# A change to a kernel

A Trainium2 kernel in raw Bass. Each change is traced through the code before it is run; then its result is given, and at the end why.

## The inputs

From the reference program:

~~~python
D_MODEL = 1024
BATCH = 1
SEQ = 512
DEPTH = 1
N_HEADS = 16
N_KV_HEADS = 2
GROUP = N_HEADS // N_KV_HEADS
HEAD_DIM = 64
WINDOW = 128
BLOCK = 128
ATTN_SCALE = 1.0 / math.sqrt(HEAD_DIM)
NEG_INF = -1e30
POOL_WINDOWS = (2, 4, 8, 16)
N_POOL_GROUPS = len(POOL_WINDOWS)
POOL_GROUP = 128
POOL_W = N_POOL_GROUPS * POOL_GROUP
Q_W = N_HEADS * HEAD_DIM
KV_W = N_KV_HEADS * HEAD_DIM
IN_W = Q_W + 2 * KV_W + POOL_W + 2 * D_MODEL
SPLITS = (Q_W, Q_W + KV_W, Q_W + 2 * KV_W, Q_W + 2 * KV_W + POOL_W, Q_W + 2 * KV_W + POOL_W + D_MODEL)
PEER_HEADS = 8
N_KEYS = 128
N_EXPERTS = N_KEYS * N_KEYS
D_KEY = 256
D_HALF = D_KEY // 2
PEER_TOPK = 16
PEER_CHUNK = 128
EPS = 1e-5
MIX_WIDTH = D_MODEL
RWKV_WIDTH = MIX_WIDTH // 2
RWKV_HEAD_DIM = 64
RWKV_HEADS = RWKV_WIDTH // RWKV_HEAD_DIM
RWKV_DECAY_LORA = 64
RWKV_AAA_LORA = 64
RWKV_GATE_LORA = 128
RWKV_GN_EPS = 64e-5
GLA_WIDTH = MIX_WIDTH - RWKV_WIDTH
GLA_HEADS = 4
GLA_DV = GLA_WIDTH // GLA_HEADS
GLA_DK = GLA_DV // 2
def setup_inputs(seed=0):
    out = dict(first_inputs(seed))
    for name, value in second_inputs(seed + 1).items():
        if name != "x":
            out[name + "_2"] = value
    return out
def setup_inputs(seed=0):
    import zlib
    import numpy as np
    out = dict(_drawn_inputs(seed))
    spreads = {}
    factors = {'attn_sinks': 7.405, 'rwkv_ln_b_2': 6.218, 'gla_a_up_2': 3.82, 'ple_gate_b_2': 8.0}
    for name, (base, spread) in spreads.items():
        noise = np.random.default_rng([zlib.crc32(name.encode()), seed]).standard_normal(out[name].shape)
        drawn = base * np.exp(spread * noise) if base else spread * noise
        out[name] = __import__('jax').numpy.asarray(drawn.astype(out[name].dtype))
    for name, factor in factors.items():
        out[name] = (out[name] * factor).astype(out[name].dtype)
    return out
~~~

## The kernel

This version passes the check below. Parts that the changes do not touch are left out, as marked.

~~~python
from contextlib import ExitStack
import numpy as np
import concourse.bass as bass
from concourse import mybir
F32 = mybir.dt.float32
F32R = mybir.dt.float32r
U32 = mybir.dt.uint32
ALU = mybir.AluOpType
ACT = mybir.ActivationFunctionType
AXX = mybir.AxisListType.X
P = 128
T = 512
D = 1024
DC = D // P
BANK = 4
# ... lines 16 to 18 left out
NH, NKV, HD = 16, 2, 64
# ... lines 20 to 32 left out
C = 64
NCH = T // C
RC = 4
GP = 2
FFC = 2816 // P
class Count:
    def __init__(self, sem, base=0, per=0, i=0):
        self.sem, self.start, self.n, self.per, self.i = sem, base, 0, per, i
    def inc(self, ins):
        ins.then_inc(self.sem, 1)
        self.n += 1
    def at(self):
        return self.start + self.n + (self.i * self.per if self.per else 0)
    def wait(self, eng):
        eng.wait_ge(self.sem, self.at())
class Dense:
    def __init__(self, ctx, nc, ps, weights):
        def sem(name):
            return ctx.enter_context(nc.semaphore(name))
        self.raw = ctx.enter_context(nc.sbuf_tensor("weights_raw", [P, RAW, D], F32))
        self.hi = ctx.enter_context(nc.sbuf_tensor("weights_high", [P, SPLIT, D], F32R))
        self.lo = ctx.enter_context(nc.sbuf_tensor("weights_low", [P, SPLIT, D], F32R))
        self.weights, self.total = weights, weights.shape[0]
        self.acc = [ps[:, k, :] for k in range(BANK)]
        self.loaded = [sem(f"weights_loaded{k}") for k in range(RAW)]
        self.high, self.split, self.used = sem("weights_high_done"), sem("weights_split"), sem("weights_used")
        self.free = [sem(f"accumulator_read{k}") for k in range(BANK)]
        self.slots = 0
        self.units = 0
# ... lines 62 to 82 left out
class Cursor:
    def __init__(self, dense):
        self.d, self.slots, self.units = dense, dense.slots, dense.units
# ... lines 86 to 121 left out
        at = (self.slots + j) % SPLIT
# ... lines 123 to 155 left out
        u, at = self.units + s, (self.slots + s) % SPLIT
# ... lines 157 to 180 left out
class Norm:
    def __init__(self, ctx, nc, ps, mean, eps):
        def sem(n):
            return ctx.enter_context(nc.semaphore(n))
        self.sq, self.sum, self.rstd_ok, self.full, self.high, self.low = (sem(n) for n in (
            "norm_squares", "norm_summed", "norm_rstd", "norm_scaled", "norm_high", "norm_low"))
        self.squared, self.added, self.reduced = ([sem(f"{n}{w}") for w in range(2)] for n in (
            "norm_chunk_squared", "norm_chunk_added", "norm_total_reduced"))
        self.rstd = ctx.enter_context(nc.sbuf_tensor("norm_rstd_tile", [P, T], F32))
        self.tmp = ctx.enter_context(nc.sbuf_tensor("norm_tmp", [P, 2, T], F32))
        self.total = ctx.enter_context(nc.sbuf_tensor("norm_totals", [P, 2, T], F32))
        self.ps, self.mean, self.eps = ps, mean, eps
        self.n, self.r, self.splits, self.uses = 0, 0, 0, [0, 0]
    def square(self, act, k, src):
        at = self.n + k
# ... lines 196 to 201 left out
        at = self.n + k
# ... lines 203 to 206 left out
    def chunk_square(self, act, w, c, src, scale=1.0):
        if c == 0:
# ... lines 209 to 211 left out
            dst = self.total[:, w, :]
        else:
            if c > 1:
                act.wait_ge(self.added[w], (DC - 1) * self.uses[w] + c - 1)
            dst = self.tmp[:, w, :]
        act.activation(dst, src, ACT.Square, scale=scale).then_inc(self.squared[w], 1)
# ... lines 218 to 229 left out
    def root(self, act, eps, bank, nth=0):
# ... lines 231 to 239 left out
        at = DC * self.splits
# ... lines 241 to 307 left out
    where, at = {}, 0
# ... lines 309 to 311 left out
    return where, np.ascontiguousarray(np.concatenate([v for _, v in parts], 1))
# ... lines 313 to 345 left out
    where, at = {}, 0
# ... lines 347 to 349 left out
    return where, np.ascontiguousarray(np.concatenate([v for _, v in parts], 1).astype(np.float32))
class Kernel:
    def __init__(self, nc):
        self.nc, self.spent = nc, []
    def semaphore(self, name):
        self.spent.append(self.nc.alloc_semaphore(name))
        return self.spent[-1]
# ... lines 357 to 360 left out
def first_mixer(nc, k, dram):
    dense, norm, par, h, ps, consts = k.dense, k.norm, k.par, k.h, k.ps, k.consts
    with ExitStack() as ctx:
        def sb(name, shape, dt=F32):
            return ctx.enter_context(nc.sbuf_tensor(name, shape, dt))
        sem = k.semaphore
# ... lines 367 to 461 left out
        norm.close(squares=DC, roots=1, splits=1)
# ... lines 463 to 472 left out
        with nc.Block() as block:
# ... lines 474 to 486 left out
            def _(act):
# ... lines 488 to 490 left out
                def gate(x, m):
# ... lines 492 to 558 left out
        norm.close(totals=(1, 0))
        dense.close(20, 3 * DC)
def attention(nc, k, q, keys, vals, masks, zp, yp, xn, ga, gp):
# ... lines 562 to 565 left out
    with ExitStack() as ctx:
        def sb(name, shape, dt=F32):
            return ctx.enter_context(nc.sbuf_tensor(name, shape, dt))
        sem = k.semaphore
# ... lines 570 to 590 left out
        with nc.Block() as block:
# ... lines 592 to 703 left out
            def _(act):
# ... lines 705 to 713 left out
                def gate_out(j):
                    dst, bias = (ga, par("b_ga")) if j < DC else (gp, par("b_gp"))
# ... lines 716 to 734 left out
class Experts:
# ... lines 736 to 741 left out
    def __init__(self, ctx, nc, k, dram):
        sem = k.semaphore
        self.k, self.dram = k, dram
        self.ut = NE // P
        self.act_out = ctx.enter_context(nc.sbuf_tensor("expert_activation", [P, 2, TD], F32))
        self.gelu, self.product, self.read = sem("expert_activated"), sem("table_product"), sem("table_bank_read")
        self.a_stored = [sem(f"activation_stored{n}") for n in range(2)]
        self.t_stored = [sem(f"table_stored{n}") for n in range(2)]
        self.made, self.weighted = sem("onehots_made"), sem("onehots_weighted")
        self.a_in = [sem(f"activation_loaded{n}") for n in range(self.AR)]
        self.g_in = [sem(f"table_group_loaded{n}") for n in range(2)]
        self.part, self.coef, self.summed, self.added = (sem(n) for n in (
            "coefficient_parts", "coefficients_ready", "expert_sums_ready", "expert_sums_added"))
# ... lines 755 to 758 left out
    dense, norm, ps, h, consts = k.dense, k.norm, k.ps, k.h, k.consts
# ... lines 760 to 1037 left out
        norm.close(roots=1, splits=1, totals=(1, 1))
        dense.close(BASE, BASE)
        dense.close(2 * ex.ut, 0)
class Rows:
    R, N = 4, P // 2
    HALVES = (slice(0, GT), slice(GT, 2 * GT))
    def __init__(self, ctx, nc, k, dram, xn, sel):
        def sb(name, shape, dt=F32):
            return ctx.enter_context(nc.sbuf_tensor(name, shape, dt))
# ... lines 1047 to 1055 left out
        self.turned, self.copied, self.chosen, self.numbered, self.indexed, self.used, self.activated, self.weighed = (
            k.semaphore(n) for n in ("inputs_turned", "inputs_copied", "choices_turned", "rows_numbered", "rows_indexed",
                                     "row_used", "rows_activated", "rows_weighed"))
        self.loaded = [k.semaphore(f"row_loaded{r}") for r in range(self.R)]
# ... lines 1060 to 1114 left out
    def add_rows(self, dve, n, tiles):
        last = tiles - 8
        for s in range(n * self.N // last, min((n + 1) * self.N // last, self.N)):
# ... lines 1118 to 1121 left out
            else:
                ins = dve.scalar_tensor_tensor(out=self.x[:, :], in0=row, scalar=by, in1=self.x[:, :], op0=ALU.mult, op1=ALU.add)
# ... lines 1124 to 1128 left out
def top16(dve, link, rows, values, val, idx, spare, last=None):
    for r in range(2):
        part = slice(8 * r, 8 * r + 8)
# ... lines 1132 to 1148 left out
class Choose:
    LINKS = 5 * PH + 10
    def __init__(self, ctx, nc, k, rank, sel):
        def sb(name, shape, dt=F32):
            return ctx.enter_context(nc.sbuf_tensor(name, shape, dt))
# ... lines 1154 to 1164 left out
        self.chain, self.shifted, self.exped, self.picked, self.turned, self.out = (k.semaphore(n) for n in (
# ... lines 1166 to 1229 left out
class RankKeys:
# ... lines 1231 to 1233 left out
    def __init__(self, ctx, nc, k, dram, xn):
        def sb(name, shape, dt=F32):
            return ctx.enter_context(nc.sbuf_tensor(name, shape, dt))
        M = self.M
        self.k, self.dram, self.xn = k, dram, xn
        self.keys = sb("sub_keys", [P, M, NK])
        self.v = sb("key_values", [P, M, NB, TK])
        self.ix = sb("key_indices", [P, M, NB, TK])
        self.spare = sb("spare_column", [P, 1])
        self.qy = sb("expert_queries", [P, BANK, T])
        self.sc = sb("key_scores", [P, 2, NB, NK])
        self.tv, self.ti = sb("top_values", [P, 2, NB, TK]), sb("top_indices", [P, 2, NB, TK], U32)
        self.loaded, self.scored, self.copied, self.ranked, self.chain = (k.semaphore(n) for n in (
            "sub_keys_loaded", "key_scores_product", "key_scores_copied", "keys_ranked", "rank_chain"))
# ... lines 1248 to 1262 left out
        dense, norm, ps = k.dense, k.norm, k.ps
# ... lines 1264 to 1291 left out
    def scalar(self, act):
        k, M, qy, sc = self.k, self.M, self.qy, self.sc
        dense, norm, ps = k.dense, k.norm, k.ps
# ... lines 1295 to 1298 left out
        def copy_scores(m, place):
            act.wait_ge(self.scored, m)
            act.wait_ge(self.ranked, m)
            act.activation(sc[:, place, :, :].rearrange("p b n -> p (b n)"), ps[:, 5 + place, :],
                           ACT.Copy).then_inc(self.copied, 1)
        def step(i, n, m):
            w.high(act, i, n, BANK)
            w.full_wait(act, i, n)
            act.activation(qy[:, n, :], dense.acc[n], ACT.Copy).then_inc(dense.free[n], 1)
# ... lines 1308 to 1311 left out
    def vector(self, dve):
        norm, sc, tv, ti = self.k.norm, self.sc, self.tv, self.ti
# ... lines 1314 to 1316 left out
        with dve.Fori(0, self.M // 2) as mm:
            for place in range(2):
# ... lines 1319 to 1325 left out
                link.inc(dve.tensor_copy(self.v[:, at, :, :], tv[:, place:place + 1, :, :]))
                link.inc(dve.tensor_copy(self.ix[:, at, :, :], ti[:, place:place + 1, :, :]))
                assert link.n == self.LINKS
def second_mixer(nc, k, dram):
    with ExitStack() as ctx:
        gate = ctx.enter_context(nc.sbuf_tensor("rwkv_gate_then_out", [P, RC, T], F32))
        bonus = ctx.enter_context(nc.sbuf_tensor("rwkv_bonus_then_gla_out", [P, RC, T], F32))
# ... lines 1333 to 1343 stand in the diff
                ob = last.enter_context(nc.sbuf_tensor("gla_directions", [P, 2, RC, T], F32))
                gla_scan(nc, k, gi.q, gi.kx, gi.v, gi.ends, ob)
                gla_output(nc, k, ob, gg, out)
        with ExitStack() as inner:
            u = inner.enter_context(nc.sbuf_tensor("mixer_projected", [P, DC, T], F32))
            xs = pair(inner, nc, "mixed", DC)
            project_mixed(nc, k, u, xs, lambda t: (gate if t < RC else out)[:, t % RC, :])
def project_mixed(nc, k, u, xs, mixed):
    dense, norm, par, h = k.dense, k.norm, k.par, k.h
    rounded, split, scaled, added = (k.semaphore(n) for n in ("mixed_high", "mixed_low", "projection_scaled", "mixer_added"))
    with nc.Block() as block:
# ... lines 1355 to 1363 left out
        def _(act):
# ... lines 1365 to 1368 left out
            for m in range(DC):
# ... lines 1370 to 1372 left out
                act.activation(u[:, m, :], acc, ACT.Copy).then_inc(free, 1)
# ... lines 1374 to 1396 left out
    norm.close(squares=DC, roots=1, totals=(1, 0))
    dense.close(DC, DC)
def add_scaled(dve, norm, u, gain, h, scaled, added, after=lambda c: None):
# ... lines 1400 to 1405 left out
        dve.tensor_tensor(u[:, c, :], u[:, c, :], norm.rstd[:, :], ALU.mult).then_inc(scaled, 1)
        if c:
            add(c - 1)
# ... lines 1409 to 1415 stand in the diff
    U = 2 * GP
    with ExitStack() as ctx:
        def sb(name, shape, dt=F32):
            return ctx.enter_context(nc.sbuf_tensor(name, shape, dt))
        sem = k.semaphore
        xn = pair(ctx, nc, "mix_in_2", DC)
        z = sb("rwkv_z", [P, LOW, T])
# ... lines 1423 to 1436 stand in the diff
                return late.enter_context(nc.sbuf_tensor(name, shape, F32))
            cum = norm.tmp
            e = sbl("decay_exps", [P, 2, NCH, C + 1])
            ei = sbl("decay_exps_inverse", [P, 2, T])
            st = sbl("scan_stage", [P, 2, 5, T])
        summed, final = sem("mean_squares_joined"), sem("final_rms_ready")
        (zeroed, loaded, mixes, shifted, low_ready, made, taken, raw, sqd, clamped, logs, root, rkr, chain, cumd, exd,
         unit) = (sem(n) for n in (
             "shift_margins_zeroed", "rwkv_small_weights_loaded", "shift_factors_ready", "z_shifted", "low_rank_activated",
             "small_product", "small_product_taken", "kk_unscaled", "kk_squares_ready", "kk_squares_clamped", "kk_logs",
# ... lines 1447 to 1457 stand in the diff
        def by_chunk(x):
            return x.rearrange("p (n t) -> p n t", n=NCH)
# ... lines 1460 to 1473 stand in the diff
                    w.load(sp, 0, s, SLOTS)
                    for u in {5: (0,), 6: (1,), 7: (2, 3)}.get(s, ()):
                        sp.wait_ge(taken, LOWS + u + 1)
                        store(u, dram["gla_decay"][u])
                    if s >= Z:
                        sp.wait_ge(dense.free[s % BANK], w.units // BANK + s // BANK + 2)
# ... lines 1480 to 1492 stand in the diff
                pool.memset(zh[:, :, T + 1:T + 2], 0.0).then_inc(zeroed, 1)
                w = dense.cursor()
                for s in range(SLOTS):
                    w.low(pool, 0, s, SLOTS)
            @block.tensor
            def _(pe):
                w = dense.cursor()
                def slot(s):
                    n = s % BANK
                    w.free_wait(pe, s // BANK, n)
                    w.slot_wait(pe, 0, s, SLOTS)
                    for t in range(DC):
                        if s == 0:
                            norm.ready(pe, t)
                        mm = product(pe, dense.acc[n], w.weights(s), t, chunk(xn, t), t == 0, t == DC - 1)
                    mm.then_inc(dense.used, 1)
                def small_product(p, lhs, rhs):
                    if p >= BONUSES:
                        pe.wait_ge(clamped, p - BONUSES + 1)
                    elif p >= 4:
                        pe.wait_ge(taken, p - 3)
                    pe.matmul(small(p), lhs, rhs, start=True, stop=True).then_inc(made, 1)
                def decays(n):
# ... lines 1516 to 1525 stand in the diff
                for n in range(4):
                    decays(n)
                slot(8)
                for n in range(4, 2 * RC):
# ... lines 1530 to 1545 stand in the diff
                    pe.wait_ge(rkr, n + 1)
                    small_product(BONUSES + n, consts("half"), tmp[:, n, :])
                for s in range(Z, SLOTS):
                    slot(s)
            @block.scalar
            def _(act):
# ... lines 1552 to 1558 left out
                def slot(s):
                    n = s % BANK
                    w.high(act, 0, s, SLOTS)
                    act.wait_ge(dense.used, w.slots + s + 1)
                    if s >= Z:
                        act.activation(stage(U + s - Z), dense.acc[n], ACT.Copy).then_inc(dense.free[n], 1)
                        return
                    m = ORDER[s]
                    turn = [s in group for group in GROUPS].index(True)
                    if turn:
                        act.wait_ge(shifted, turn)
                    act.activation(z[:, m, :], dense.acc[n], ACT.Copy, scale=keep[:, m:m + 1])
                    act.activation(zh[:, s - GROUPS[turn][0], 1:T + 1], dense.acc[n], ACT.Copy,
                                   scale=part[:, m:m + 1]).then_inc(dense.free[n], 1)
# ... lines 1573 to 1576 left out
                def gla_decay(u):
                    act.wait_ge(made, LOWS + u + 1)
                    act.activation(stage(u), small(LOWS + u), ACT.Identity,
                                   bias=par("a_b")[:, u:u + 1]).then_inc(taken, 1)
                def decays(n):
                    act.wait_ge(made, DECAYS + n + 1)
                    dst = lw[:, n, :] if n < RC else lw[:, n, ::-1]
                    act.activation(dst, small(DECAYS + n), ACT.Sigmoid, bias=par("w0")[:, n:n + 1]).then_inc(taken, 1)
# ... lines 1585 to 1588 left out
                act.wait_ge(shifted, 1)
# ... lines 1590 to 1603 left out
                for n in range(RC):
                    act.wait_ge(made, AS + n + 1)
                    act.activation(aa[:, n, :], small(AS + n), ACT.Sigmoid, bias=par("a0")[:, n:n + 1]).then_inc(taken, 1)
                slot(10)
                for n in range(RC):
                    act.wait_ge(made, GATES + n + 1)
                    act.activation(gate[:, n, :], small(GATES + n), ACT.Copy).then_inc(taken, 1)
# ... lines 1611 to 1630 stand in the diff
                    act.activation(ei[:, u % 2, :], cum[:, u % 2, :], ACT.Exp, scale=-DECAY).then_inc(exd, 1)
                for s in range(Z, SLOTS):
                    slot(s)
                    if FIRST <= s < FIRST + 2 * RC:
                        exps(s - FIRST)
                act.sem_inc(dense.free[3], 1)
            @block.vector
            def _(dve):
# ... lines 1639 to 1641 left out
                dve.tensor_scalar(part[:, :], par("mu")[:, 0:LOW], 0.5, None, ALU.mult).then_inc(mixes, 1)
# ... lines 1643 to 1647 left out
                link.wait(dve)
# ... lines 1649 to 1654 left out
                def shift(turn, first, count):
                    for s in GROUPS[turn]:
                        dve.wait_ge(dense.free[s % BANK], w.units // BANK + s // BANK + 2)
                    zt = z[:, first:first + count, :]
                    link.inc(dve.tensor_tensor(zt, zt, zh[:, 0:count, 0:T], ALU.add))
                    link.wait(dve)
                    dve.tensor_tensor(zt, zt, zh[:, 0:count, 2:T + 2], ALU.add).then_inc(shifted, 1)
                    dve.wait_ge(shifted, turn + 1)
                shift(0, W, 3)
                shift(1, K, RC)
                for n in range(RC):
                    dve.tensor_scalar(kk[:, n, :], z[:, K + n, :], par("k_k")[:, n:n + 1], None, ALU.mult).then_inc(raw, 1)
                shift(2, R, RC)
# ... lines 1668 to 1673 stand in the diff
                                                      op0=ALU.add, op1=ALU.mult))
                link.wait(dve)
                for n in range(RC):
# ... lines 1677 to 1707 stand in the diff
                                             in1=before, op0=ALU.mult, op1=ALU.mult)
                    dve.tensor_tensor(by_chunk(st[:, u % 2, 1, :]), by_chunk(z[:, R + c, time]), now, ALU.mult)
# ... lines 1710 to 1715 stand in the diff
    def __init__(self, k, scan, number, uses):
        self.ps = k.ps[:, number, :]
        self.made = k.semaphore(f"{scan}_bank{number}_made")
        self.read = k.semaphore(f"{scan}_bank{number}_read")
        self.uses = uses
        self.reads = sum(r for _, r in uses)
    def place(self, name):
        n = [u for u, _ in self.uses].index(name)
        return n, sum(r for _, r in self.uses[:n]), self.uses[n][1]
    def free(self, pe, i, name):
        pe.wait_ge(self.read, i * self.reads + (self.place(name)[1] + 1))
    def full(self, eng, i, name):
        eng.wait_ge(self.made, i * len(self.uses) + (self.place(name)[0] + 2))
    def taken(self, eng, i, name):
        _, before, own = self.place(name)
        eng.wait_ge(self.read, i * self.reads + (before + own + 1))
class Turns:
    def __init__(self, k, ps, number, name, keys):
        self.ps = ps[:, number, :]
        self.made, self.read = k.semaphore(f"{name}_made"), k.semaphore(f"{name}_read")
        self.place = {key: n for n, key in enumerate(keys)}
    def free(self, pe, key):
        if self.place[key]:
            pe.wait_ge(self.read, self.place[key])
    def full(self, eng, key):
# ... lines 1741 to 1747 stand in the diff
    LAST = LV - 1
    HALVES = (slice(0, C), slice(C, 2 * C))
    with ExitStack() as ctx:
# ... lines 1751 to 1758 stand in the diff
        mk, lk = sb("k_r_products", [P, 2, U, C]), sb("k_a_products", [P, 2, U, C])
        bl = sb("L_level", [P, 2, U, C])
        w = sb("L_level_times_X", [P, U, C])
        X = sb("X", [P, U, C])
        sa = sb("sa_by_token", [P, U, C])
        S = sb("state", [P, U, C])
        XT = norm.tmp[:, :, :].rearrange("p n (u t) -> p n u t", u=U)
# ... lines 1766 to 1773 stand in the diff
        xr = [sem(f"X_turned{g}") for g in range(2)]
        chain = [sem(f"state_chain{g}") for g in range(2)]
        levels = range(1, LV)
        wb = [Turns(k, k.ps, g, f"rwkv_W{g}", [(f"W{l}", i) for i in range(NCH) for l in levels]) for g in range(2)]
# ... lines 1778 to 1788 left out
        def half(g):
            return slice(g * H, g * H + H)
        def view(bank, width):
            return bank.ps[:, 0:H * width].rearrange("p (u t) -> p u t", u=H)
        def mask(name):
            return consts(name)[:, None, :].to_broadcast([P, H, C])
# ... lines 1795 to 1816 stand in the diff
                load_ar(2)
                for i in range(2, NCH):
                    load_bkv(i)
                    if i + 1 < NCH:
                        load_ar(i + 1)
# ... lines 1822 to 1844 left out
            def _(pe):
                def product(bank, key, g, width, terms, at=0, last=True):
# ... lines 1847 to 1854 left out
                    if last:
                        mm.then_inc(bank.made, 1)
# ... lines 1857 to 1862 left out
                def scores(i, g, kind):
                    if g == 0 and kind == 0:
                        pe.wait_ge(ar_in[i % 3], i // 3 * 16 + 16)
                        pe.wait_ge(bkv_in, i * 16 + 16)
# ... lines 1867 to 2107 left out
def rwkv_output(nc, k, dram, gate, bonus, ys, gg):
    ps, par, consts, y = k.ps, k.par, k.consts, ys
    with ExitStack() as ctx:
        def sb(name, shape, dt=F32):
            return ctx.enter_context(nc.sbuf_tensor(name, shape, dt))
        sem = k.semaphore
        sq = sb("group_squares", [P, RC, T])
        sums, chain, mean, cen, sqd, var, lnd, root = (sem(n) for n in (
# ... lines 2116 to 2170 left out
class GlaInputs:
    def __init__(self, persist, ctx, nc, k, dram):
        def sb(where, name, shape):
            return where.enter_context(nc.sbuf_tensor(name, shape, F32))
        self.k, self.dram = k, dram
        self.U, self.MID = 2 * GP, C // 2 - 1
        self.v = sb(persist, "gla_v", [P, 2, GP, NCH, 2 * C])
        self.q, self.kx = sb(persist, "gla_q_scaled", [P, self.U, T]), sb(persist, "gla_k_scaled", [P, self.U, T])
        self.ends = sb(persist, "gla_chunk_decay", [P, self.U, NCH])
        self.la, self.t1 = sb(ctx, "log_decay", [P, self.U, T]), sb(ctx, "log_decay_tail", [P, self.U, T])
        self.z = sb(ctx, "gla_z", [P, 2 * RC, T + 2])
        (self.zeroed, self.la_in, self.z_in, self.absed, self.exped, self.tails, self.tailed, self.summed, self.centred,
         self.endd, self.clamped, self.conv, self.silu, self.rise, self.fall, self.scaled) = (k.semaphore(n) for n in (
             "gla_margins_zeroed", "gla_decay_loaded", "gla_z_loaded", "gla_decay_abs", "gla_decay_exp", "gla_decay_tail",
             "gla_decay_log", "gla_decay_summed", "gla_decay_centred", "gla_ends_summed", "gla_decay_clamped", "conv_ready",
             "silu_ready", "gla_rise_ready", "gla_fall_ready", "gla_scaled"))
# ... lines 2187 to 2233 left out
    def vector(self, dve, i, l):
        par, la, t1, ends, MID = self.k.par, self.la, self.t1, self.ends, self.MID
# ... lines 2236 to 2275 left out
        if i in (NCH - 2, NCH - 1):
            dve.wait_ge(self.silu, 2 * GP)
            back = i == NCH - 2
            for p in range(GP):
                u = GP + p if back else p
                time = slice(None, None, -1) if back else slice(None)
# ... lines 2282 to 2294 left out
def gla_scan(nc, k, q, kx, v, ends, ob):
    consts = k.consts
    U, H = 2 * GP, GP
    with ExitStack() as ctx:
        def sb(name, shape, dt=F32):
            return ctx.enter_context(nc.sbuf_tensor(name, shape, dt))
        sem = k.semaphore
# ... lines 2302 to 2304 left out
        S = sb("gla_state", [P, U, P])
# ... lines 2306 to 2314 left out
        with nc.Block() as block:
# ... lines 2316 to 2329 left out
            def _(pe):
# ... lines 2331 to 2344 left out
                def back(i, g):
                    sc, tr, o, st = banks[g]
# ... lines 2347 to 2391 left out
            def _(dve):
# ... lines 2393 to 2401 left out
                def state(i, g):
                    st = banks[g][3]
# ... lines 2404 to 2422 left out
def gla_output(nc, k, ob, gg, out):
    ps, par, consts = k.ps, k.par, k.consts
    with ExitStack() as ctx:
        sq = ctx.enter_context(nc.sbuf_tensor("gla_squares", [P, RC, T], F32))
        sums, sqd, var, lnd, root, gained = (k.semaphore(n) for n in (
# ... lines 2428 to 2461 left out
def feed_forward(nc, k, dram):
    dense, norm, par, h = k.dense, k.norm, k.par, k.h
    with ExitStack() as ctx:
        f = pair(ctx, nc, "ffn_hidden", FFC)
        turns = FFC // 2
        with ExitStack() as inner:
            xn = pair(inner, nc, "ffn_in", DC)
            sg = inner.enter_context(nc.sbuf_tensor("ffn_silu", [P, 2, T], F32))
            tmp = inner.enter_context(nc.sbuf_tensor("ffn_hidden_full", [P, 2, T], F32))
            rounded, split = k.semaphore("ffn_hidden_rounded"), k.semaphore("ffn_hidden_split")
# ... lines 2472 to 2515 left out
def down_and_embedding(nc, k, dram, f):
    dense, norm, par, h = k.dense, k.norm, k.par, k.h
    PC, KT = 2, (DC, DC, FFC - 2 * DC)
    PER, DOWN, PACKED = len(KT), len(KT) * DC, DC // (DC // PC)
    with ExitStack() as ctx:
        def sb(name, shape):
            return ctx.enter_context(nc.sbuf_tensor(name, shape, F32))
# ... lines 2523 to 2527 left out
        loaded, prounded, psplit, scaled, added, rounded, split, gated, escaled, eadded, stored = (k.semaphore(n) for n in (
# ... lines 2529 to 2658 left out
        norm.close(roots=2, totals=(1, 1))
        dense.close(DOWN + PACKED + DC, 3 * DC)
class Columns:
    def __init__(self, tile, where, first=0):
        self.tile, self.where, self.first = tile, where, first
    def __call__(self, name):
        at, n = self.where[name]
        return self.tile[:, at - self.first:at - self.first + n]
def build(nc, dram, param_at, const_at, out):
    k = Kernel(nc)
    k.dram = dram
    dram["result"] = out
    with ExitStack() as ctx:
        def sb(name, shape, dt=F32):
            return ctx.enter_context(nc.sbuf_tensor(name, shape, dt))
        k.boot = ctx.enter_context(nc.semaphore("tables_loaded"))
# ... lines 2675 to 2682 left out
        k.norm = Norm(ctx, nc, k.ps, k.consts("mean"), k.par)
# ... lines 2684 to 2688 left out
def kernel(**inputs):
# ... lines 2690 to 2699 left out
    arrays = {
# ... lines 2701 to 2712 left out
    wide = 2 * GP * P + RC * P
    w_rwkv = np.zeros((D, 15 * P), np.float32)
    w_rwkv[:, 0:rw] = w2[:, 0:rw]
    w_rwkv[:, 14 * P:15 * P] = w2[:, rw:gl]
    low = gl + wide + RC * P
    for d in range(2):
# ... lines 2719 to 2733 stand in the diff
    down = np.zeros((DC, P, 3 * D), np.float32)
    down[:, :, 0:FFC * P] = tiles(a["ffn_down_2"][0])
    stream.append(down.reshape(DC, P, 3, D).transpose(0, 2, 1, 3).reshape(3 * DC, P, D))
    stream += [packed_tiles(a["ple_proj_2"][0]), tiles(a["ple_gate_2"][0])]
    arrays["weights"] = np.concatenate(stream, 0)
    arrays["u_rows"] = np.ascontiguousarray(a["u_experts"][0])
    arrays["p"] = np.ascontiguousarray(a["p_2"][0, 0].T.reshape(2, P, T).transpose(1, 0, 2))
    nc = bacc.Bacc("TRN2", target_bir_lowering=False, num_devices=1)
    dram = {n: nc.dram_tensor(f"in_{n}", v.shape, F32, kind="ExternalInput").ap() for n, v in arrays.items()}
    at, n = const_at["inv_count"]
# ... lines 2744 to 2749 left out
    dram["scan"] = nc.dram_tensor("scan_vectors", (P, 5, 2 * RC, T), F32, kind="Internal").ap()
# ... lines 2751 to 2754 left out
~~~

## The check

Each version is built for the chip and then run in the instruction-level simulator with its race detector on. The run must end, and the outputs must be finite and agree with the reference within bounds. A version can fail by a data race, a semaphore race, a deadlock, NaN or inf, wrong values, a read of memory that it has not written, or a refusal by the build. The simulator fills memory that was never written with NaN and refuses most reads of bytes that still belong to an earlier tile.

## Change 1, to the kernel above

~~~diff
--- before.py
+++ after.py
@@ -1333,11 +1333,12 @@
         out = bonus
         with ExitStack() as inner:
             ends = inner.enter_context(nc.sbuf_tensor("rwkv_chunk_decay", [P, 2 * RC, NCH], F32))
-            mixer_inputs(nc, k, dram, gate, bonus, ends)
+            chunks = ScanChunks(inner, nc, k, dram)
+            mixer_inputs(nc, k, dram, gate, bonus, ends, chunks)
             ys = inner.enter_context(nc.sbuf_tensor("rwkv_scan_out", [P, 2 * RC, T], F32))
             with ExitStack() as temps:
                 gi = GlaInputs(inner, temps, nc, k, dram)
-                rwkv_scan(nc, k, dram, ends, ys, gi)
+                rwkv_scan(nc, k, dram, ends, ys, gi, chunks)
             gg = inner.enter_context(nc.sbuf_tensor("gla_gate", [P, RC, T], F32))
             rwkv_output(nc, k, dram, gate, bonus, ys, gg)
             with ExitStack() as last:
@@ -1409,7 +1410,26 @@
     add(DC - 1)
 DECAY = -float(np.exp(-0.5))
 ORDER = (12, 13, 14, 4, 5, 6, 7, 0, 1, 2, 3, 8, 9, 10, 11)
-def mixer_inputs(nc, k, dram, gate, bonus, ends):
+class ScanChunks:
+    def __init__(self, ctx, nc, k, dram):
+        width = RC * T
+        self.place = ctx.enter_context(nc.sbuf_tensor("a_and_kk_then_chunks", [P, 9 * C * 2 * RC], F32))
+        self.aa, self.kk = (self.place[:, n * width:(n + 1) * width].rearrange("p (c t) -> p c t", c=RC) for n in range(2))
+        at = 3 * 2 * 2 * RC * C
+        self.ar = self.place[:, 0:at].rearrange("p (i a u t) -> p i a u t", i=3, a=2, u=2 * RC)
+        self.bkv = self.place[:, at:].rearrange("p (a u t) -> p a u t", a=3, u=2 * RC)
+        self.scan = dram["scan"]
+        self.ar_in = [k.semaphore(f"chunk_a_and_r_loaded{n}") for n in range(3)]
+        self.bkv_in = k.semaphore("chunk_b_k_v_loaded")
+    def part(self, kinds, i):
+        return self.scan[:, kinds, :, i * C:(i + 1) * C].rearrange("p a u t -> p (a u) t")
+    def load_ar(self, sp, i):
+        sp.dma_start(self.ar[:, i % 3, :, :, :].rearrange("p a u t -> p (a u) t"),
+                     self.part(slice(0, 2), i)).then_inc(self.ar_in[i % 3], 16)
+    def load_bkv(self, sp, i):
+        sp.dma_start(self.bkv[:, :, :, :].rearrange("p a u t -> p (a u) t"),
+                     self.part(slice(2, 5), i)).then_inc(self.bkv_in, 16)
+def mixer_inputs(nc, k, dram, gate, bonus, ends, chunks):
     dense, norm, par, h, ps, consts = k.dense, k.norm, k.par, k.h, k.ps, k.consts
     R, K, V, W, A, G, LOW = 0, RC, 2 * RC, 3 * RC, 3 * RC + 1, 3 * RC + 2, 3 * RC + 3
     Z, GZ = len(ORDER), 3 * RC
@@ -1423,14 +1443,14 @@
         keep, part = sb("shift_keep", [P, LOW]), sb("shift_part", [P, LOW])
         gains, other = sb("both_gains", [P, DC]), norm.total[:, 0, :]
         lw = sb("decay_sigmoid", [P, 2 * RC, T])
-        aa, kk = sb("a_then_b", [P, RC, T]), sb("kk", [P, RC, T])
+        aa, kk = chunks.aa, chunks.kk
         gz = sb("gla_stage", [P, 2, T])
         with ExitStack() as early:
             def sbe(name, shape):
                 return early.enter_context(nc.sbuf_tensor(name, shape, F32))
             zh = sbe("shift_neighbours", [P, BANK, T + 2])
-            w_up, a_up, g_up = sbe("decay_up", [P, 2, RC * P]), sbe("a_up", [P, RC * P]), sbe("gate_up", [P, RC * P])
-            gla_up = sbe("gla_decay_up", [P, U, P])
+            w_up, g_up = sbe("decay_up", [P, 2, RC * P]), sbe("gate_up", [P, RC * P])
+            a_gla_up = sbe("a_and_gla_decay_up", [P, RC * P])
             sq, tmp = sbe("kk_squares", [P, RC, T]), sbe("rwkv_inputs_tmp", [P, RC, T])
         with ExitStack() as late:
             def sbl(name, shape):
@@ -1447,11 +1467,11 @@
              "kk_roots", "r_k_products", "rwkv_inputs_chain", "decay_sums_ready", "decay_exps_ready", "unit_staged"))
         stored = [sem(f"unit_stored{n}") for n in range(2)]
         gstored = [sem(f"gla_part_stored{n}") for n in range(2)]
-        vst = sem("forward_v_stored")
+        vst, v_back = sem("forward_v_stored"), sem("backward_v_turned")
         LOWS, DECAYS, AS, GATES, SQUARES, BONUSES = 0, U, U + 2 * RC, U + 3 * RC, U + 4 * RC, U + 5 * RC
         SLOTS = Z + GZ
         one_set = sem("decay_ones_set")
-        FIRST = Z + 1
+        FIRST = Z
         GROUPS = (range(0, 3), range(3, 7), range(7, 11), range(11, 15))
         def small(p):
             return ps[:, 4 + p % 4, :]
@@ -1460,14 +1480,15 @@
         with nc.Block() as block:
             @block.sync
             def _(sp):
-                for dst, name in ((w_up[:, :, :], "w_up"), (a_up[:, :], "a_up"), (g_up[:, :], "g_up"),
-                                  (gla_up[:, :, :], "gla_up")):
+                for dst, name in ((w_up[:, :, :], "w_up"), (a_gla_up[:, :], "a_gla_up"), (g_up[:, :], "g_up")):
                     sp.dma_start(dst, dram[name]).then_inc(loaded, 16)
                 w = dense.cursor()
                 def store(n, dst):
                     sp.dma_start(dst, gz[:, n % 2, :]).then_inc(gstored[n % 2], 16)
                 def store_unit(u):
                     sp.wait_ge(unit, u + 1)
+                    if u >= RC:
+                        sp.wait_ge(v_back, u - RC + 1)
                     kinds = 4 if u < RC else 5
                     sp.dma_start(dram["scan"][:, 0:kinds, u, :], st[:, u % 2, 0:kinds, :]).then_inc(stored[u % 2], 16)
                 for s in range(SLOTS):
@@ -1480,13 +1501,20 @@
                         store(U + s - Z, dram["gla_z"][s - Z])
                     if FIRST + 1 <= s <= FIRST + 2 * RC:
                         store_unit(s - FIRST - 1)
-                sp.wait_ge(shifted, 4)
-                for c in range(RC):
-                    sp.dma_start(dram["scan"][:, 4, c, :], z[:, V + c, :]).then_inc(vst, 16)
+                    if FIRST + 2 <= s < FIRST + 2 + RC:
+                        c = s - FIRST - 2
+                        sp.wait_ge(shifted, 4)
+                        sp.dma_start(dram["scan"][:, 4, c, :], z[:, V + c, :]).then_inc(vst, 16)
+                    if s == FIRST + 2 * RC + 1:
+                        for n in range(2):
+                            sp.wait_ge(stored[n], 16 * RC)
+                        sp.wait_ge(vst, 16 * RC)
+                        chunks.load_ar(sp, 0)
+                        chunks.load_bkv(sp, 0)
                 for n in range(2):
-                    sp.wait_ge(stored[n], 16 * RC)
                     sp.wait_ge(gstored[n], 16 * (U + GZ) // 2)
-                sp.wait_ge(vst, 16 * RC)
+                sp.wait_ge(chunks.ar_in[0], 16)
+                sp.wait_ge(chunks.bkv_in, 16)
             @block.gpsimd
             def _(pool):
                 pool.memset(zh[:, :, 0:1], 0.0).then_inc(zeroed, 1)
@@ -1516,10 +1544,10 @@
                     small_product(DECAYS + n, w_up[:, n // RC, (n % RC) * P:(n % RC + 1) * P], z[:, W, :])
                 for s in range(6):
                     slot(s)
-                pe.wait_ge(loaded, 64)
+                pe.wait_ge(loaded, 48)
                 pe.wait_ge(shifted, 1)
                 for u in range(U):
-                    small_product(LOWS + u, gla_up[:, u, :], z[:, A, :])
+                    small_product(LOWS + u, a_gla_up[HD:P, u * P:(u + 1) * P], z[HD:P, A, :])
                 slot(6)
                 slot(7)
                 pe.wait_ge(low_ready, 1)
@@ -1530,16 +1558,16 @@
                     decays(n)
                 slot(9)
                 for n in range(RC):
-                    small_product(AS + n, a_up[:, n * P:(n + 1) * P], z[:, A, :])
+                    small_product(AS + n, a_gla_up[0:HD, n * P:(n + 1) * P], z[0:HD, A, :])
                 slot(10)
                 pe.wait_ge(low_ready, 2)
                 for n in range(RC):
                     small_product(GATES + n, g_up[:, n * P:(n + 1) * P], z[:, G, :])
                 slot(11)
-                slot(12)
                 for n in range(RC):
                     pe.wait_ge(sqd, n + 1)
                     small_product(SQUARES + n, consts("half"), sq[:, n, :])
+                slot(12)
                 slot(13)
                 slot(14)
                 for n in range(RC):
@@ -1611,20 +1639,24 @@
                 for n in range(RC):
                     act.wait_ge(raw, n + 1)
                     act.activation(sq[:, n, :], kk[:, n, :], ACT.Square).then_inc(sqd, 1)
-                for s in (11, 12, 13):
-                    slot(s)
+                slot(11)
+                slot(12)
                 for n in range(RC):
                     act.wait_ge(clamped, n + 1)
                     act.activation(sq[:, n, :], sq[:, n, :], ACT.Ln).then_inc(logs, 1)
-                slot(14)
+                slot(13)
                 for n in range(RC):
                     act.wait_ge(logs, n + 1)
                     act.activation(sq[:, n, :], sq[:, n, :], ACT.Exp, scale=-0.5).then_inc(root, 1)
+                slot(14)
                 def exps(u):
                     if u >= 2:
                         act.wait_ge(unit, u - 1)
                     else:
                         act.wait_ge(one_set, 1)
+                    if u >= RC:
+                        act.wait_ge(stored[u % 2], 16 * (u // 2))
+                        act.activation(st[:, u % 2, 4, ::-1], z[:, V + u - RC, :], ACT.Copy).then_inc(v_back, 1)
                     act.wait_ge(cumd, u + 1)
                     act.activation(e[:, u % 2, :, 1:], by_chunk(cum[:, u % 2, :]), ACT.Exp,
                                    scale=DECAY).then_inc(exd, 1)
@@ -1668,6 +1700,9 @@
                 dve.wait_ge(taken, AS + RC)
                 for n in range(RC):
                     link.inc(dve.tensor_scalar(tmp[:, n, :], aa[:, n, :], -1.0, par("k_a")[:, n:n + 1], ALU.add, ALU.mult))
+                for n in range(RC):
+                    dve.wait_ge(made, SQUARES + n + 1)
+                    dve.tensor_scalar(sq[:, n, :], small(SQUARES + n), 1e-24, None, ALU.max).then_inc(clamped, 1)
                 link.wait(dve)
                 for n in range(RC):
                     link.inc(dve.scalar_tensor_tensor(out=z[:, K + n, :], in0=tmp[:, n, :], scalar=1.0, in1=z[:, K + n, :],
@@ -1677,31 +1712,28 @@
                     dve.scalar_tensor_tensor(out=tmp[:, n, :], in0=z[:, R + n, :], scalar=par("r_k")[:, n:n + 1],
                                              in1=z[:, K + n, :], op0=ALU.mult, op1=ALU.mult).then_inc(rkr, 1)
                 for n in range(RC):
-                    dve.wait_ge(made, SQUARES + n + 1)
-                    dve.tensor_scalar(sq[:, n, :], small(SQUARES + n), 1e-24, None, ALU.max).then_inc(clamped, 1)
-                shift(3, V, RC)
-                for n in range(RC):
                     dve.wait_ge(root, n + 1)
                     link.inc(dve.tensor_tensor(kk[:, n, :], kk[:, n, :], sq[:, n, :], ALU.mult))
                 link.wait(dve)
                 for n in range(RC):
                     link.inc(dve.tensor_tensor(aa[:, n, :], aa[:, n, :], kk[:, n, :], ALU.mult))
-                for n in range(RC):
-                    dve.wait_ge(made, BONUSES + n + 1)
-                    link.inc(dve.tensor_tensor(bonus[:, n, :], small(BONUSES + n), z[:, V + n, :], ALU.mult))
-                link.wait(dve)
+                dve.wait_ge(root, RC)
                 dve.memset(e[:, :, :, 0:1], 1.0).then_inc(one_set, 1)
-                for u in range(2 * RC):
-                    c = u % RC
-                    time = slice(None) if u < RC else slice(None, None, -1)
+                def decay_sums(u):
                     if u >= 2:
                         dve.wait_ge(exd, 2 * (u - 1))
                     dve.tensor_tensor_scan(cum[:, u % 2, :], consts("chunk_start"), lw[:, u, :], 0.0,
                                            ALU.mult, ALU.add).then_inc(cumd, 1)
+                decay_sums(0)
+                shift(3, V, RC)
+                link.wait(dve)
+                for u in range(2 * RC):
+                    c = u % RC
+                    time = slice(None) if u < RC else slice(None, None, -1)
+                    if u + 1 < 2 * RC:
+                        decay_sums(u + 1)
                     if u >= 2:
                         dve.wait_ge(stored[u % 2], 16 * (u // 2))
-                    if u >= RC:
-                        dve.tensor_copy(st[:, u % 2, 4, ::-1], z[:, V + c, :])
                     dve.wait_ge(exd, 2 * (u + 1))
                     now, before, inverse = e[:, u % 2, :, 1:], e[:, u % 2, :, 0:C], ei[:, u % 2, :]
                     dve.scalar_tensor_tensor(out=by_chunk(st[:, u % 2, 0, :]), in0=by_chunk(kk[:, c, time]), scalar=-1.0,
@@ -1710,6 +1742,9 @@
                     dve.tensor_tensor(st[:, u % 2, 2, :], aa[:, c, time], inverse, ALU.mult)
                     dve.tensor_copy(ends[:, u, :], now[:, :, C - 1])
                     dve.tensor_tensor(st[:, u % 2, 3, :], z[:, K + c, time], inverse, ALU.mult).then_inc(unit, 1)
+                for n in range(RC):
+                    dve.wait_ge(made, BONUSES + n + 1)
+                    dve.tensor_tensor(bonus[:, n, :], small(BONUSES + n), z[:, V + n, :], ALU.mult)
         norm.close(roots=1, splits=1)
         dense.close(SLOTS, SLOTS + 1)
 class Bank:
@@ -1741,7 +1776,7 @@
         eng.wait_ge(self.made, self.place[key] + 1)
     def taken(self, eng, key):
         eng.wait_ge(self.read, self.place[key] + 1)
-def rwkv_scan(nc, k, dram, ends, ys, gla):
+def rwkv_scan(nc, k, dram, ends, ys, gla, chunks):
     consts, norm = k.consts, k.norm
     U, H = 2 * RC, RC
     LV = 6
@@ -1751,8 +1786,7 @@
         def sb(name, shape, dt=F32):
             return ctx.enter_context(nc.sbuf_tensor(name, shape, dt))
         sem = k.semaphore
-        ar = sb("chunk_a_and_r", [P, 3, 2, U, C])
-        bkv = sb("chunk_b_k_v", [P, 3, U, C])
+        ar, bkv, ar_in, bkv_in = chunks.ar, chunks.bkv, chunks.ar_in, chunks.bkv_in
         bkt = sb("b_and_k_by_token", [P, 2, 2, U, C])
         vt = sb("v_by_token", [P, 2, U, C])
         L = sb("L_transposed", [P, U, C])
@@ -1766,8 +1800,6 @@
         mb = norm.total[:, :, :].rearrange("p n (u t) -> p n u t", u=U)
         rr = norm.rstd[:, :].rearrange("p (u t) -> p u t", u=U)
         zeroed = sem("state_zeroed")
-        ar_in = [sem(f"chunk_a_and_r_loaded{n}") for n in range(3)]
-        bkv_in = sem("chunk_b_k_v_loaded")
         lev = [sem(f"L_levels_masked{g}") for g in range(2)]
         first = [sem(f"X_transposed_first_level{g}") for g in range(2)]
         ready = [sem(f"X_transposed_started{g}") for g in range(2)]
@@ -1795,22 +1827,16 @@
         with nc.Block() as block:
             @block.sync
             def _(sp):
-                def scan_in(kinds, i):
-                    return dram["scan"][:, kinds, :, i * C:(i + 1) * C].rearrange("p a u t -> p (a u) t")
                 def load_ar(i):
                     if i >= 3:
                         for g in range(2):
                             tb[g].full(sp, ("y", i - 3))
-                    sp.dma_start(ar[:, i % 3, :, :, :].rearrange("p a u t -> p (a u) t"),
-                                 scan_in(slice(0, 2), i)).then_inc(ar_in[i % 3], 16)
+                    chunks.load_ar(sp, i)
                 def load_bkv(i):
                     if i:
                         for g in range(2):
                             hb[g].full(sp, ("v_t", g, i - 1))
-                    sp.dma_start(bkv[:, :, :, :].rearrange("p a u t -> p (a u) t"),
-                                 scan_in(slice(2, 5), i)).then_inc(bkv_in, 16)
-                load_ar(0)
-                load_bkv(0)
+                    chunks.load_bkv(sp, i)
                 load_ar(1)
                 gla.sync(sp)
                 load_bkv(1)
@@ -2719,15 +2745,14 @@
         w_rwkv[:, rw + 32 * d:rw + 32 * d + 16] = w2[:, low + 16 * d:low + 16 * d + 16]
     stream += [tiles(w_rwkv)[list(ORDER)], tiles(w2[:, gl:low])]
     w_up = np.zeros((P, 2, RC * P), np.float32)
-    gla_up = np.zeros((P, 2, GP * P), np.float32)
+    a_gla_up = np.zeros((P, 2, GP * P), np.float32)
     for d in range(2):
         w_up[64 * d:64 * d + 64, d] = a["rwkv_w_up_2"][0, d]
-        gla_up[64 + 32 * d:64 + 32 * d + 16, d] = a["gla_a_up_2"][0, d]
-    a_up = np.zeros((P, RC * P), np.float32)
-    a_up[0:64] = a["rwkv_a_up_2"][0]
-    arrays["w_up"], arrays["a_up"] = w_up, a_up
+        a_gla_up[64 + 32 * d:64 + 32 * d + 16, d] = a["gla_a_up_2"][0, d]
+    a_gla_up = a_gla_up.reshape(P, RC * P)
+    a_gla_up[0:64] = a["rwkv_a_up_2"][0]
+    arrays["w_up"], arrays["a_gla_up"] = w_up, a_gla_up
     arrays["g_up"] = np.ascontiguousarray(a["rwkv_g_up_2"][0])
-    arrays["gla_up"] = gla_up.reshape(P, 2 * GP, P)
     stream.append(tiles(a["w_out_2"][0]))
     gate, up = tiles(a["ffn_gate_2"][0]), tiles(a["ffn_up_2"][0])
     stream.append(np.stack([gate, up], 1).reshape(2 * FFC, P, D))
~~~

### Trace

1. Hunks in order.
- second_mixer: `chunks = ScanChunks(inner, ...)` is created before mixer_inputs and passed to both users.
- ScanChunks: one tile `place` of 9*64*8 = 4608 floats. `aa` is 0..2047 and `kk` 2048..4095; `ar` is 0..3071 and `bkv` 3072..4607. It holds the `ar_in` and `bkv_in` semaphores and the DMA helpers.
- Tiles: `aa`/`kk` become views; `a_up` and `gla_up` merge into `a_gla_up` [128, 512].
- Semaphore `v_back` is new; `FIRST` goes from Z+1 to Z.
- sync: three small loads, a `v_back` wait, `vst` stores inside the loop, and chunk 0 loaded at s == FIRST+9.
- tensor: `loaded` 48, half-height products, SQUARES before slot 12.
- scalar: slots 13 and 14 interleave with Ln and Exp; the backward v copy moves here.
- vector: clamps earlier; `e` memset and `decay_sums(0)` ahead of `shift(3, V, RC)`; bonus last.
- rwkv_scan: uses `chunks`, with the chunk 0 loads removed.
- host: packs `a_gla_up`.

2. Merged weights. With HD = 64, the a product uses `a_gla_up[0:HD, ...]` with `z[0:HD, A, :]`, and the GLA product uses `[HD:P]` on both operands. Both pairs start at matching partitions, 0 and 64, which the Trainium skill's TensorE page allows as row positions. Host rows 0..63 are overwritten by a_up, while rows 64+32d..+15 hold the GLA part; columns u*128 match the reshape of (2, 256). Three loads give 3*16 = 48, the value waited for.

3. Early chunk load. Could chunk 0 land on live `aa` or `kk`? Z = 15 and SLOTS = 27, so the load falls at s = 24, inside the loop. `ar` slot 0 takes floats 0..1023 (aa rows 0,1); `bkv` takes 3072..4607 (kk rows 2,3 and the tail). Before it, `sp.wait_ge(stored[n], 16 * RC)` asks 64 on each parity, which is four stores each. Unit 7 is stored at s = 23, after `unit` 8, whose increment sits on the last DVE instruction of that unit, after the reads of kk and aa. `vst` 64 covers the four forward v stores at s = 17..20. The DRAM bytes are therefore complete, and the block's final waits on `ar_in[0]` and `bkv_in` close the loads.

4. Backward v on the scalar engine. For u = 4, `act.wait_ge(unit, u - 1)` needs 3, which follows shift(3) on DVE; `stored[0]` >= 32 covers units 0 and 2. Unit 6 needs 48, which includes unit 4's five-kind store. The store of unit 4 waits `v_back` 1, and unit 7 waits 4. The counts agree.

5. Deadlock in the shifted unit loop. exps(0) follows slot(15) and needs `one_set` 1 and `cumd` 1, both raised by DVE after `root`, which ACT raises before slot 14. At u = 0 DVE issues decay_sums(1) without a wait and then needs exd 2. At u = 1 decay_sums(2) needs exd 2, which exps(0) has given. At u = 2 it needs exd 4 and stored[0] >= 16, supplied by store_unit(0) at s = 16. At u = 7 stored[1] >= 48 comes from units 1, 3, 5, the last at s = 21. No cycle appears in these printed waits. SQUARES comes after PE slot 11, and its squares precede ACT slot 11, so the clamps are fed.

6. Memory sharing of `early` and `late`. The early stack is closed before `with ExitStack() as late:` opens, so late tiles reuse its bytes. Early begins with `zh` [P, 4, 514], 8224 bytes per partition, then w_up to 12320, g_up to 14368, a_gla_up to 16416, sq to 24608, tmp to 32800. Late begins with `e` [P, 2, 8, 65], 4160 bytes, then `ei` 4096 bytes to 8256, then `st`. If the freed space is handed out again from the same base, `e` and `ei` lie on `zh`. A top-down order would also put `e` on part of `zh`, since each is the first tile of its stack.

7. Is `zh` dead when `e` is first written? Before the change, `shift(3, V, RC)` came ahead of the memset. Now the order on DVE is: `dve.wait_ge(root, RC)`, `dve.memset(e[:, :, :, 0:1], 1.0).then_inc(one_set, 1)`, `decay_sums(0)`, then `shift(3, V, RC)`. That shift reads `zh[:, 0:count, 0:T]` and `zh[:, 0:count, 2:T + 2]` with count 4, the whole neighbour buffer. The new root wait shows that ACT has finished Exp on `sq` and its compute before that; it says nothing about this shift's reads of `zh`.

8. First trip in numbers. ACT writes `zh` rows 0, 1, 2 in slots 11, 12, 13, all before its Exp ops. The memset then puts 1.0 at floats 0, 65, 130, ..., 975 of the shared bytes, which fall in zh rows 0 and 1. shift(3) adds those ones into z[:, V..V+1]. There is no DVE wait on `one_set` between memset and shift: the waits there are cumulative `dense.free` counts. The VectorE page warns that a same-engine read after write is not made safe by program order, so this overlap is itself unordered by any semaphore.

9. The other engine. After slot(15), ACT runs exps(0): `act.wait_ge(one_set, 1)`, `act.wait_ge(cumd, 1)`, then writes e[:, 0, :, 1:] and ei[:, 0], bytes up to 6208 of the region, covering zh rows 0..2 and the start of row 3. Does anything hold it until shift(3) has read? Slot(15) waits `dense.used`; PE reaches it after the bonus products, which need `rkr` and `clamped`, both raised by DVE earlier than the shift. `shifted` 4 is waited only by SP at s = 17. Nothing printed closes this, so ACT's writes and DVE's reads of the same bytes are unordered.

10. Remaining places. decay_sums(u+1) waits exd 2u, so cum of the same parity has been read. Bonus reads banks 4..7, which nothing in the block reuses after BONUSES. In rwkv_scan, ar chunk 0 and bkv chunk 0 have already been counted as 16, so the `i // 3 * 16 + 16` and `i * 16 + 16` waits still hold.

11. Weighing. The load-ahead, the packing and the counts hold. The fault is moving the `e` memset and the first decay sum ahead of the last reader of `zh`. It yields unordered accesses between DVE and ACT, and memset against shift on DVE, which the race detector should report before any output comparison. The corrupted v values would fail later in any case. The forecast is a data race, with wrong values as the second possibility.

Verdict before the run: it fails with a data race (chance of passing: 7 in 100).

### Result

The version failed with a data race.

~~~text
RaceCondition: Single-core race (core 0)
READ(shift_neighbours) without proper synchronization with prior op WRITE(decay_exps) which is DVE instruction #2052, but this READ is only synchronized with DVE instructions through #2047.
Prior Instruction I-12734 : DVE Memset wait:S[kk_roots]>=4 out=[dt.float32@decay_exps_set:[[1040, 128], [65, 16]]] mode=Const constant=1065353216  update:S[decay_ones_set]++1
Current Instruction I-12740 : DVE TensorTensor wait:S[accumulator_read2]>=19 out=[dt.float32@rwkv_z_set+4096:[[7680, 128], [1, 2048]]] in=[dt.float32@rwkv_z_set+4096:[[7680, 128], [1, 2048]], dt.float32@shift_neighbours_set:[[2056, 128], [514, 4], [1, 512]]] op=AluOpType.add  update:S[rwkv_inputs_chain]++1
~~~

## Trying a fix

Steps 7 and 8 found this fault: the prior write is the `decay_exps` memset, DVE #2052; the read of `shift_neighbours` is the first add of `shift(3, V, RC)`, synchronized only through #2047. The memset, which also releases step 9's ACT writes, must follow that shift; `decay_sums(0)` may stay.

~~~diff
--- before.py
+++ after.py
@@ -1719,5 +1719,4 @@
                     link.inc(dve.tensor_tensor(aa[:, n, :], aa[:, n, :], kk[:, n, :], ALU.mult))
                 dve.wait_ge(root, RC)
-                dve.memset(e[:, :, :, 0:1], 1.0).then_inc(one_set, 1)
                 def decay_sums(u):
                     if u >= 2:
@@ -1727,4 +1726,5 @@
                 decay_sums(0)
                 shift(3, V, RC)
+                dve.memset(e[:, :, :, 0:1], 1.0).then_inc(one_set, 1)
                 link.wait(dve)
                 for u in range(2 * RC):
~~~

The shift ends by waiting for `shifted` 4, so both reads of `zh` are over before the memset, and `exps(0)` waits for `one_set`. The shift needs only ACT slots 11 to 14, which precede `exps(0)`, so no cycle arises. Unit 1 overwrites part of `tmp` only after `exd`, which follows PE slot 15 and the bonus products. Left-out lines and the unrun chunk reuse remain the risk. Chance of passing: 85 in 100.

The patched version passed the check.

The run confirms the order "memset after `shift(3, V, RC)`" and the rest of change 1 as patched; it was not run on a chip. The patch cures the fault, because the ones are no longer written over bytes still to be read. It gives up only the early memset, so `exps(0)` waits for that shift again, while `decay_sums(0)` stays ahead. No run tested the other hunks one by one.

## Why change 1 failed

A tile of a later scope that reuses freed bytes may be written only after the last read or write of the earlier tile there. The overlap comes from the message; that program order does not make a same-engine read after write safe is stated on the Trainium skill's VectorE page. Before the change, `shift(3, V, RC)` came first, and its closing `dve.wait_ge(shifted, turn + 1)` put the reads of `zh` before the memset. A chip would be harmed too: even if the memset landed in time, ones would replace neighbour values and be added into `z` (not run).

The trace in hindsight. Steps 6 to 8 decided it: shared bytes, a moved memset, no wait before the shift. Step 9 is false in "covering zh rows 0..2": counted from the same base, `e[:, 0]` ends at byte 2080 and `ei[:, 0]` spans 4160 to 6208, so row 1 (2056 to 4112) gets only its first 24 bytes. It is also false in "waited only by SP at s = 17": that SP wait runs at s = 17, 18, 19 and 20, and DVE itself waits for `shifted` 4 at the end of `shift(3, V, RC)`; in the failing version neither holds back the writes of `exps(0)`. The ACT against DVE overlap that step 9 names is not in the message; in the patched version `one_set` is raised only after the shift, and `exps(0)` waits for it. Step 11 is false in counting the first decay sum as part of the fault: it writes `cum`, which is `norm.tmp`, and the patched version passed with it still ahead of the shift. The message settles that `e` shares bytes with `zh`; it does not show which of the two placements of step 6 holds.

To carry over. When a first write to a tile of a later scope is moved earlier, check every remaining read or write of the earlier scope's tile on the same bytes, and keep each of them ahead of that write, with a wait or an explicit drain between; a wait after the write would order the pair but still give a later reader the wrong data. The patched code has such a wait on the same Vector queue, and no run tested it without one.
